# A change to a kernel

A Trainium2 kernel in raw Bass. Each change is traced through the code before it is run; then its result is given, and at the end why.

## The inputs

From the reference program:

~~~python
D_MODEL = 1024
BATCH = 1
SEQ = 256
DEPTH = 2
GRID_W = 64
CTX_LEN = 256
EPS = 1e-6
POOL_WINDOWS = (2, 4, 8, 16)
POOL_GROUP = 64
POOL_WIDTH = POOL_GROUP * len(POOL_WINDOWS)
MLA_HEADS = 8
MLA_NOPE = 64
MLA_ROPE = 32
MLA_QK = MLA_NOPE + MLA_ROPE
MLA_V = 64
MLA_Q_RANK = 384
MLA_KV_RANK = 256
MLA_WIDTH = MLA_HEADS * MLA_V
MLA_SCALE = MLA_QK ** -0.5
ROPE_BASE = 10000.0
Q_BLOCK = 128
ML_HEADS = 4
ML_DK = 64
ML_DV = 64
ML_WIDTH = ML_HEADS * ML_DV
ML_CHUNK = 64
NEG_INIT = -1e30
MIX_WIDTH = POOL_WIDTH + MLA_WIDTH + ML_WIDTH
IN_SIZES = (POOL_WIDTH, MLA_Q_RANK, MLA_KV_RANK, MLA_ROPE, ML_WIDTH, ML_WIDTH, ML_WIDTH, ML_WIDTH, 4 * ML_HEADS)
IN_WIDTH = 1968
PEER_HEADS = 8
PEER_KEYS = 128
PEER_EXPERTS = PEER_KEYS * PEER_KEYS
PEER_DKEY = 256
PEER_TOPK = 16
PEER_BLOCK = 128
kernel_name = "hybrid_pool_mla_mlstm_peer_dit"
_drawn_inputs = setup_inputs
def setup_inputs(seed: int = 0) -> dict:
    key = jax.random.key(seed)
    ks = jax.random.split(key, 32)
    nrm = lambda k, shape, s: jax.random.normal(k, shape, jnp.float32) * s
    D = D_MODEL
    i_bias = nrm(ks[20], (DEPTH, 2, ML_HEADS), 0.1)
    f_bias = 3.0 + nrm(ks[21], (DEPTH, 2, ML_HEADS), 0.5)
    gate_bias = jnp.stack([i_bias[:, 0], f_bias[:, 0], i_bias[:, 1], f_bias[:, 1]], axis=1).reshape(DEPTH, 4 * ML_HEADS)
    return {
        "x": nrm(ks[0], (BATCH, SEQ, D), 1.0),
        "c": nrm(ks[1], (BATCH, D), 1.0),
        "ctx": nrm(ks[2], (BATCH, CTX_LEN, D), 1.0),
        "c_ctx": nrm(ks[3], (D,), 1.0),
        "norm1_gain": 1.0 + nrm(ks[4], (DEPTH, D), 0.1),
        "norm2_gain": 1.0 + nrm(ks[5], (DEPTH, D), 0.1),
        "w_ada": nrm(ks[6], (DEPTH, D, 6 * D), 0.5 * D ** -0.5),
        "b_ada": nrm(ks[7], (DEPTH, 6 * D), 0.02),
        "w_in": nrm(ks[8], (DEPTH, D, IN_WIDTH), D ** -0.5),
        "pool_w": nrm(ks[9], (DEPTH, len(POOL_WINDOWS), POOL_GROUP, POOL_GROUP), POOL_GROUP ** -0.5),
        "pool_scale": 1.0 + nrm(ks[10], (DEPTH, POOL_WIDTH), 0.1),
        "mla_q_norm": 1.0 + nrm(ks[11], (DEPTH, MLA_Q_RANK), 0.1),
        "mla_kv_norm": 1.0 + nrm(ks[12], (DEPTH, MLA_KV_RANK), 0.1),
        "w_uq": nrm(ks[13], (DEPTH, MLA_Q_RANK, MLA_HEADS * MLA_QK), MLA_Q_RANK ** -0.5),
        "w_ukv": nrm(ks[14], (DEPTH, MLA_KV_RANK, MLA_HEADS * (MLA_NOPE + MLA_V)), MLA_KV_RANK ** -0.5),
        "q_norm": 1.0 + nrm(ks[15], (DEPTH, MLA_QK), 0.1),
        "k_norm": 1.0 + nrm(ks[16], (DEPTH, MLA_QK), 0.1),
        "ml_gate_bias": gate_bias,
        "ml_out_norm": 1.0 + nrm(ks[17], (DEPTH, ML_HEADS, ML_DV), 0.1),
        "w_out": nrm(ks[18], (DEPTH, MIX_WIDTH, D), MIX_WIDTH ** -0.5),
        "peer_wq": nrm(ks[19], (DEPTH, D, PEER_HEADS * PEER_DKEY), D ** -0.5),
        "peer_subkeys": nrm(ks[22], (DEPTH, PEER_HEADS, 2, PEER_KEYS, PEER_DKEY // 2), (PEER_DKEY // 2) ** -0.5),
        "peer_u": nrm(ks[23], (DEPTH, PEER_EXPERTS, D), D ** -0.5),
        "peer_v": nrm(ks[24], (DEPTH, PEER_EXPERTS, D), 1.0),
    }
def setup_inputs(seed=0):
    import zlib
    import numpy as np
    out = dict(_drawn_inputs(seed))
    spreads = {}
    factors = {'mla_q_norm': 3.724, 'q_norm': 3.897, 'k_norm': 3.409}
    for name, (base, spread) in spreads.items():
        noise = np.random.default_rng([zlib.crc32(name.encode()), seed]).standard_normal(out[name].shape)
        drawn = base * np.exp(spread * noise) if base else spread * noise
        out[name] = jnp.asarray(drawn.astype(out[name].dtype))
    for name, factor in factors.items():
        out[name] = (out[name] * factor).astype(out[name].dtype)
    return out
~~~

## The kernel

This version passes the check below. Parts that the changes do not touch are left out, as marked.

~~~python
from collections import namedtuple
from contextlib import ExitStack
import numpy as np
import concourse.bass as bass
from concourse import mybir
ALU = mybir.AluOpType
ACT = mybir.ActivationFunctionType
AX = mybir.AxisListType
F32 = mybir.dt.float32
I32 = mybir.dt.int32
U32 = mybir.dt.uint32
P = 128
D = 1024
KC = D // P
SEQ = 256
CTX = 256
COLS = SEQ + CTX
DEPTH = 2
# ... lines 19 to 34 left out
HALF = P // 2
WT = 256
BIG = KC * WT
ADA_TILES = 6 * D // WT
# ... lines 39 to 44 stand in the diff
OUT_TILES = D // WT
UQ_COLS = 3 * 384
LAYER_TILES = ADA_TILES + IN_TILES + OUT_TILES + 1
FAST = 7
# ... lines 49 to 82 left out
def rest_at(n):
    return 13 + 2.85 * n
def parts(p):
    return ((0,), (1,)) if alone(p) else ((0, 1),)
def span(ts):
    return slice(P * ts[0], P * ts[-1] + P)
# ... lines 89 to 104 left out
FIRST, HELD = 4, 8
# ... lines 106 to 125 left out
        at = BEHIND_AT + 203
# ... lines 127 to 139 left out
        at = BEHIND_AT + 180
# ... lines 141 to 151 left out
        use = min((u for u in uses(e, out_places) if u[2] <= m < u[3]), key=lambda u: last.get(u, -1))
# ... lines 153 to 164 left out
PB_ADA, PB_G1, PB_G2, PB_PS, PB_QN, PB_KVN, PB_GI, PB_GF = 0, 48, 56, 64, 66, 69, 71, 72
PB_QG, PB_KG, PB_ML = 73, 73 + QK, 73 + 2 * QK
PB = PB_ML + MH * MD
C_ID, C_ONE = 0, 128
C_MASK = 256
C_INV = C_MASK + DIRS * 384
C_COS = C_INV + 2 * 256
C_SIN = C_COS + 32
# ... lines 173 to 179 stand in the diff
        at = BASE[p]
        uses = []
        for t in range(IN_TILES):
            own = [n for n, g in enumerate(groups(p)) if g[2] == t]
# ... lines 184 to 194 left out
    fast = [(0, "ada", j, j - 20, j - 20) for j in range(ADA_FIRST)]
    fast += [(0, "rest", n, rest_at(n), rest_at(n)) for n in range(REST)]
# ... lines 197 to 237 left out
        at = next(part, None)
# ... lines 239 to 243 left out
        at = next(head[2], None)
# ... lines 245 to 250 left out
    for at in part:
# ... lines 252 to 255 left out
        self.at = next(part, None)
# ... lines 257 to 261 left out
        self.sem = ctx.enter_context(nc.semaphore(name))
        self.counts = counts
        self.starts = [sum(counts[:n]) for n in range(len(counts))]
    def at(self, phase, n):
        assert 0 < n <= self.counts[phase]
        return self.starts[phase] + n
def build(nc, x_in, c_in, par_in, con_in, w_in, wq_in, uq_in, pw_in, uv_tabs, out):
    with ExitStack() as ctx:
        def sb(name, shape, dt=F32):
            return ctx.enter_context(nc.sbuf_tensor(name, shape, dt))
        def sem(name):
            return ctx.enter_context(nc.semaphore(name))
        def signal(name, *counts):
            return Signal(ctx, nc, name, counts)
        bank = [ctx.enter_context(nc.psum_tensor(f"bank{i}", [P, 512], F32)) for i in range(6)]
        acc = ctx.enter_context(nc.psum_tensor("bank67", [P, 1024], F32))
        bank += [acc[:, 0:512], acc[:, 512:1024]]
        b_query, b_aside = bank[5], bank[4]
        xT = sb("xT", [P, KC, COLS])
        hT = sb("hT", [P, 2, KC, SEQ])
# ... lines 282 to 288 stand in the diff
        rms = sb("rms", [P, SEQ])
        gcol = sb("gcol", [P, 2, 4, 8])
        gst = sb("gst", [P, 4])[0:8]
        rowss = sb("rowss", [P, 3, 8])
        mden = sb("mden", [P, 3, 16])
        asm = sb("asm", [P, 2, 4])
        fast = sb("fast", [P, FAST, BIG])
        back = sb("back", [P, BACK, BIG])
        qring = sb("qring", [P, 2, KC + 1, P])
        hrow = sb("hrow", [P, 3, D])
        diag = sb("diag", [P, DIAGS, HALF])
        keysA = sb("keysA", [P, 2, 2, 2, PKEYS])
        keysB = sb("keysB", [P, 4, 2, 2, PKEYS])
        cand = sb("cand", [P, 896])
        s2 = sb("s2", [P, 256])
        pq = sb("pq", [P, 2, SEQ])
        yrow = sb("yrow", [P, D])
        topv = sb("topv", [P, 2, 2, PTOP])
        topiu = sb("topiu", [P, 2, 2, PTOP], U32)
        bi = sb("bi", [P, PTOP], U32)
        araw = sb("araw", [P, 2, QUAD])
        gact = sb("gact", [P, QUAD])
        coef = sb("coef", [P, QUAD])
        bv = sb("bv", [P, 2, QUAD])
        wts = sb("wts", [P, 2, QUAD])
        idx = sb("idx", [P, 2, QUAD], I32)
# ... lines 315 to 320 stand in the diff
        def part(off, a, b=None, c=None):
            if b is None:
                return mix[:, off:off + a]
# ... lines 324 to 356 left out
        ident = con[:, C_ID:C_ID + P]
        ones = con[:, C_ONE:C_ONE + P]
        ones8 = con[0:8, C_ONE:C_ONE + 1].to_broadcast([8, SEQ])
        masks = con[:, C_MASK:C_MASK + DIRS * 384].rearrange("p (e j) -> p e j", e=2)
        inv = con[:, C_INV:C_INV + 512].rearrange("p (c j) -> p c j", c=2)
# ... lines 362 to 368 stand in the diff
        def slot(e, m):
            region, place = RINGS[e][m][0]
            if region == "fast":
# ... lines 372 to 376 left out
            return hT[:, 1, :, :].rearrange("p k c -> p (k c)")
# ... lines 378 to 381 left out
        def own_h(p):
            return hT[:, PHASES[p][1], :, :]
        def cols(p):
            s = PHASES[p][1]
            return slice(s * SEQ, (s + 1) * SEQ)
        def tile_cols(p, t):
            o = PHASES[p][1] * SEQ + t * P
            return slice(o, o + P)
        def own_cols(p, j):
            ts = parts(p)[j]
            o = PHASES[p][1] * SEQ
            return slice(o + P * ts[0], o + P * ts[-1] + P)
# ... lines 394 to 406 left out
        back_landed = [sem(f"back_landed{i}") for i in range(BACK)]
        query_landed = [sem(f"query_landed{i}") for i in range(8)]
        places = sorted({entry[0] for table in RINGS for entry in table})
# ... lines 410 to 418 stand in the diff
        norms = [3 + n if n else 2 for n in ends]
        squares_ = [13 + KC * n if n else 10 for n in ends]
        chans = [KC + KC * n for n in ends]
# ... lines 422 to 426 left out
        sq_ready, sq_used = signal("sq_ready", *squares_), signal("sq_used", *squares_)
        ms_ready, rt_ready = signal("ms_ready", *norms), signal("rt_ready", *norms)
        hx_ready, h_ready = signal("hx_ready", *chans), signal("h_ready", *chans)
        in_mm, in_evac = signal("in_mm", *ng), signal("in_evac", *ng)
        pad_done = signal("pad_done", 1, 1, 1, 1)
        lnf_ready, gm_ready = signal("lnf_ready", 1, 1, 1, 1), signal("gm_ready", 1, 1, 1, 1)
        em_ready = signal("em_ready", *when(1))
        zr_mm, zr_evac = signal("zr_mm", 1, 1, 1, 1), signal("zr_evac", 1, 1, 1, 1)
        gt_mm, gc_ready = signal("gt_mm", 1, 1, 1, 1), signal("gc_ready", 1, 1, 1, 1)
        zn_ready = signal("zn_ready", *[5 if w else 2 for w in full])
        pool_ready, pool_mm, pool_out = signal("pool_ready", *when(1)), signal("pool_mm", *when(1)), signal("pool_out", *when(1))
        st_mm, marg_ready, mE_ready = signal("st_mm", *when(MH)), signal("marg_ready", *when(MH)), signal("mE_ready", *when(MH))
        mP_ready, sc_mem = signal("mP_ready", *when(2 * MH)), signal("sc_mem", *when(MH))
        num_mm, num_evac = signal("num_mm", *when(MH)), signal("num_evac", *when(MH))
        hq_ready, hsq_ready, hss_ready, hrt_ready = (signal(n, *when(1)) for n in ("hq_ready", "hsq_ready", "hss_ready", "hrt_ready"))
        ml_ready, mt_mm, mt_evac = signal("ml_ready", *when(1)), signal("mt_mm", *when(1)), signal("mt_evac", *when(1))
        qk_mm, row_evac = signal("qk_mm", *ni2), signal("row_evac", *ni2)
        row_ready, rss_ready, rsq_ready, rown_ready = (signal(n, *ni) for n in ("row_ready", "rss_ready", "rsq_ready", "rown_ready"))
        tr_mm, tr_evac = signal("tr_mm", *ni2), signal("tr_evac", *ni2)
        sc_mm, smax, e_done, p_ready = (signal(n, *when(16)) for n in ("sc_mm", "smax", "e_done", "p_ready"))
        pt_mm, pt_ready, pv_mm = (signal(n, *when(16)) for n in ("pt_mm", "pt_ready", "pv_mm"))
        attn_out = signal("attn_out", *when(8))
        out_mm, x_mid = signal("out_mm", *[KC * n for n in ends]), signal("x_mid", *[KC * n for n in ends])
# ... lines 450 to 452 left out
        pq_mm, pq_ready, psc_mm, keys_ready = (signal(n, *[len(asks) for asks in ASKS]) for n in ("pq_mm", "pq_ready", "psc_mm", "keys_ready"))
        top_done, idx_ready = signal("top_done", *each(PH)), signal("idx_ready", *each(PH))
        hr_mm, hr_ready = signal("hr_mm", *each(4)), signal("hr_ready", *each(4))
        sub_ready, ex_ready, w_ready = (signal(n, *each(QUADS)) for n in ("sub_ready", "ex_ready", "w_ready"))
        dotted, diag_ready, v_used = (signal(n, *each(SLOTS)) for n in ("dotted", "diag_ready", "v_used"))
        y_ready, yt_mm, x_part = signal("y_ready", *each(1)), signal("yt_mm", *each(2)), signal("x_part", *each(2))
# ... lines 459 to 485 left out
        def spent(p, kind, n):
            if kind == "ada":
                return ada_mm, ada_mm.at(0, n + 1)
            if kind == "rest":
                return rest_mm, rest_mm.at(0, n + 1)
# ... lines 491 to 508 left out
        def _(sp):
            def load(dst, kind, p, n, landed_):
                if kind == "uq":
                    sp.dma_start(dst[:, 0:UQ_COLS], uq_in[2 * PHASES[p][0] + n]).then_inc(landed_, 16)
                else:
                    sp.dma_start(dst, weight_rows(p, kind, n)).then_inc(landed_, 16)
            sp.dma_start(cT, c_in).then_inc(c_loaded, 16)
            sp.dma_start(con[:, :], con_in).then_inc(con_loaded, 16)
# ... lines 517 to 556 left out
        def _(g):
            def gather(e, m):
                Q, n = divmod(m, QUAD)
# ... lines 560 to 573 left out
        def _(a):
            steps = [0]
            def link(ins):
                steps[0] += 1
                ins.then_inc(act_step, 1)
                a.wait_ge(act_step, steps[0])
            def square(p, n, src, cs=slice(0, SEQ)):
                if n >= 2:
                    a.wait_ge(sq_used.sem, sq_used.at(p, n - 1))
                a.activation(sq[:, n % 2, cs], src, ACT.Square).then_inc(sq_ready.sem, 1)
            def root(p, n, cs=slice(0, SEQ)):
# ... lines 585 to 604 stand in the diff
                a.wait_ge(hx_ready.sem, hx_ready.at(p, which * KC + k + 1))
                h = own_h(p)[:, k, cs]
                a.activation(h, h, ACT.Identity, scale=A[:, l, k, s:s + 1],
                             bias=modT[:, l, shift + k, s:s + 1]).then_inc(h_ready.sem, 1)
# ... lines 609 to 623 left out
            def projected(p):
                l, s, whole = PHASES[p]
                kT, vr, mk, v1 = own(p)
                for g, (name, n, t) in enumerate(groups(p)):
                    yield in_at(g) + 3
                    a.wait_ge(in_mm.sem, in_mm.at(p, g + 1))
                    src = bank[g % 2]
                    if name == "gate":
                        a.activation(gi, src[0:8, 0:SEQ], ACT.Identity, bias=par[0:8, l, PB_GI:PB_GI + 1])
                        a.activation(gf, src[32:40, 0:SEQ], ACT.Identity, bias=par[0:8, l, PB_GF:PB_GF + 1])
                        ins = a.activation(zkc[64:64 + ROPE, :], src[64:64 + ROPE, 0:SEQ], ACT.Copy)
                    if name == "zkv":
                        ins = a.activation(zkvT[:, n, :], src[:, 0:SEQ], ACT.Copy)
                    if name == "mk":
                        ins = a.activation(mk[:, n, :], src[:, 0:SEQ], ACT.Copy)
                    if name == "pool":
                        if n == 0:
                            a.wait_ge(pad_done.sem, pad_done.at(p, 1))
                        ins = a.activation(pu[:, n, PAD:PAD + SEQ], src[:, 0:SEQ], ACT.Copy)
                    if name == "zq":
                        ins = a.activation(zqT[:, n, :], src[:, 0:SEQ], ACT.Copy)
                    if name == "v":
                        ins = a.activation(v1[:, n, :, 0:MD], src[:, 0:WT].rearrange("p (h d) -> p h d", h=MH), ACT.Copy)
                    if name == "mq":
                        ins = a.activation(mqT[:, n, :], src[:, 0:SEQ], ACT.Copy, scale=MD ** -0.5)
                    if name == "o":
                        ins = a.activation(osig[:, n, :], src[:, 0:WT], ACT.Sigmoid)
                    ins.then_inc(in_evac.sem, 1)
            def gates(p):
# ... lines 653 to 660 left out
                a.activation(zkr, bank[2][:, 0:2 * ROPE].rearrange("p (t r) -> p t r", t=2), ACT.Copy).then_inc(zr_evac.sem, 1)
# ... lines 662 to 668 left out
                a.activation(gcol[:, 0:nq, 2 * s:2 * s + 2, :], bank[2][:, 0:nq * 16].rearrange("p (q t r) -> p q t r", q=nq, t=2),
                             ACT.Copy).then_inc(gc_ready.sem, 1)
# ... lines 671 to 713 left out
            def numbers(p):
                for h in range(MH):
                    yield TIMES[p].ml + TIMES[p].ml_step * h + TIMES[p].num + 2
                    a.wait_ge(num_mm.sem, num_mm.at(p, h + 1))
                    a.activation(numS[:, :, :, h, :], memory_banks(p)[3][:, 0:260].rearrange("p (q e d) -> p q e d", q=2, e=2),
                                 ACT.Copy).then_inc(num_evac.sem, 1)
# ... lines 720 to 727 left out
                a.activation(own_h(p)[:, 6:8, :], memory_banks(p)[3].rearrange("p (c j) -> p c j", c=2), ACT.Copy).then_inc(mt_evac.sem, 1)
# ... lines 729 to 761 left out
            def row_turned(p):
                kT, vr, mk, v1 = own(p)
                qT = qTs[alone(p)]
                for j, (t, what) in enumerate(items(p)):
                    yield row_at(p, j) + 11
                    for f in range(2):
                        a.wait_ge(tr_mm.sem, tr_mm.at(p, 2 * j + f + 1))
                        a.activation((qT if what == "q" else kT)[0:QK, 4 * f:4 * f + 4, t * P:(t + 1) * P],
                                     bank[2 + f][0:QK, :].rearrange("p (h j) -> p h j", h=4), ACT.Copy).then_inc(tr_evac.sem, 1)
# ... lines 771 to 783 left out
            def prob_turned(p):
                n, pt = chunks(p), rows_of(p)[4]
                for j in range(8):
                    for f in range(2):
# ... lines 788 to 792 left out
                        a.activation(pt[:, f, 0:n, :], bank[2][:, 0:n * P].rearrange("p (j q) -> p j q", q=P), ACT.Copy).then_inc(pt_ready.sem, 1)
# ... lines 794 to 809 left out
            def asked(e, n):
# ... lines 811 to 813 left out
                src = bank[3] if n < HELD and n % 2 else b_query
                cs = span(ASKS[e][n][1])
                a.activation(pq[:, n % 2, cs], src[:, cs], ACT.Copy).then_inc(pq_ready.sem, 1)
            def keys(e, n):
                u, ts = ASKS[e][n]
                sx, h, c = u // HC, u % HC // 2, u % 2
                hp, rows = h // 2, slice(HALF * (h % 2), HALF * (h % 2) + HALF)
                a.wait_ge(psc_mm.sem, psc_mm.at(e, n + 1))
                both = b_aside[:, :].rearrange("p (t a n) -> p t a n", t=2, a=2)
                if 0 in ts:
                    if hp >= 2:
                        a.wait_ge(top_done.sem, top_done.at(e, 2 * PH * sx + 2 * (hp - 2) + 2))
                    ins = a.activation(keysA[rows, hp % 2, :, c, :], both[rows, 0, :, :], ACT.Copy)
                if 1 in ts:
                    if sx:
                        a.wait_ge(top_done.sem, top_done.at(e, PH * (2 * sx - 1) + 2 * hp + 2))
                    ins = a.activation(keysB[rows, hp, :, c, :], both[rows, 1, :, :], ACT.Copy)
                ins.then_inc(keys_ready.sem, 1)
            def rows_in(e, i, half, f):
# ... lines 833 to 836 left out
                a.activation(hrow[:, (2 * i + half) % 3, f * 512:(f + 1) * 512], b_aside[:, :], ACT.Copy).then_inc(hr_ready.sem, 1)
# ... lines 838 to 840 left out
            def gated(e, m):
                Q, n = divmod(m, QUAD)
# ... lines 843 to 846 left out
                link(a.activation(coef[:, n:n + 1], gact[:, n:n + 1], ACT.Copy, scale=wts[:, Q % 2, n:n + 1]))
                if m >= DIAGS:
                    a.wait_ge(v_used.sem, v_used.at(e, freed(e, m - DIAGS)))
                a.activation(diag[:, m % DIAGS, :], two, ACT.Copy, scale=coef[:, n:n + 1]).then_inc(diag_ready.sem, 1)
            def sums_out(e, i):
# ... lines 852 to 854 left out
                a.activation(yrow[:, :], acc[:, :], ACT.Copy).then_inc(y_ready.sem, 1)
# ... lines 856 to 869 left out
            def experts(e, behind):
                nt = nts[e]
                answer = {slot_: u for u, slot_ in ASKED[e].items()}
                for m in range(SLOTS * nt):
                    Q, n = divmod(m, QUAD)
                    i, r = divmod(Q, QUADS)
# ... lines 876 to 893 left out
                sums_out(e, nt - 1)
            a.dma_start(xT[:, :, :], x_in).then_inc(loaded, 16)
            a.dma_start(par[:, :, :], par_in).then_inc(loaded, 16)
# ... lines 897 to 903 stand in the diff
            experts(0, Behind(merge(shifted(mixer(1), BEHIND_AT), shifted(mixer(2), SECOND_AT))))
            for _ in mixer(3):
                pass
            experts(1, Behind(merge()))
        @block.vector
        def _(v):
            steps = [0]
            def link(ins):
                steps[0] += 1
                ins.then_inc(dve_step, 1)
                v.wait_ge(dve_step, steps[0])
# ... lines 915 to 923 stand in the diff
                                                op0=ALU.add, op1=ALU.mult))
# ... lines 925 to 940 stand in the diff
                if n == 1 and p:
                    v.wait_ge(hx_ready.sem, hx_ready.starts[p])
                if n == 2:
# ... lines 944 to 948 left out
                v.tensor_scalar(rms[:, cs], norm_bank(n)[:, cs], 1.0 / width, EPS, ALU.mult, ALU.add).then_inc(ms_ready.sem, 1)
            def inverse(p, n, cs=slice(0, SEQ)):
# ... lines 951 to 974 left out
            def gates(p):
# ... lines 976 to 981 left out
                v.tensor_tensor_scan(BB[:, ::-1], ones8, lf[:, ::-1], starts[1], ALU.mult, ALU.add)
                link(v.tensor_tensor_scan(BF, ones8, lf, starts[0], ALU.mult, ALU.add))
# ... lines 984 to 994 left out
                if whole:
                    v.tensor_tensor(BF, BF, MF, ALU.add)
                    link(v.tensor_tensor(BB, BB, MB, ALU.add))
                for j, (f_, b_) in enumerate(((cF, cB), (MF, MB), (BF, BB))[0:3 if whole else 1]):
                    yield at + 3 + j
                    link(v.tensor_scalar(gu, b_, con[0:8, C_DIR + 1:C_DIR + 2], None, ALU.mult))
                    link(v.scalar_tensor_tensor(out=gcm[:, j, :], in0=f_, scalar=con[0:8, C_DIR:C_DIR + 1], in1=gu,
                                                op0=ALU.mult, op1=ALU.add))
                v.sem_inc(gm_ready.sem, 1)
            def low_rank(p):
                l, s, whole = PHASES[p]
                def scaled(z, n, gains):
                    for k in range(n):
                        v.scalar_tensor_tensor(out=z[:, k, :], in0=z[:, k, :], scalar=par[:, l, gains + k:gains + k + 1],
# ... lines 1009 to 1066 left out
            def combine(p):
# ... lines 1068 to 1079 left out
                v.tensor_tensor(hs, hn[:, :, 0, :, :], hn[:, :, 1, :, :], ALU.add).then_inc(hq_ready.sem, 1)
# ... lines 1081 to 1083 left out
                v.tensor_scalar(mden[:, 0, 0:8], mden[:, 0, 0:8], 1.0 / MD, EPS, ALU.mult, ALU.add).then_inc(hss_ready.sem, 1)
# ... lines 1085 to 1092 left out
            def row_norms(p):
                l, s, whole = PHASES[p]
                rowbuf, rowsq, rtmp = rows_of(p)[0:3]
                for j, (t, what) in enumerate(items(p)):
# ... lines 1097 to 1103 left out
                    v.tensor_scalar(rowss[:, 0, :], rowss[:, 0, :], 1.0 / QK, EPS, ALU.mult, ALU.add).then_inc(rss_ready.sem, 1)
# ... lines 1105 to 1148 left out
            def residual(p, j):
                l, s, whole = PHASES[p]
                cs = span(parts(p)[j])
                for k in range(KC):
# ... lines 1153 to 1155 left out
                    v.scalar_tensor_tensor(out=x, in0=bank[k % 2][:, cs], scalar=modT[:, l, 16 + k, s:s + 1], in1=x,
                                           op0=ALU.mult, op1=ALU.add).then_inc(x_mid.sem, 1)
# ... lines 1158 to 1173 left out
            def top_keys(e, H, c, half_step):
# ... lines 1175 to 1183 left out
                else:
                    if c:
                        v.sem_inc(top_done.sem, 1)
                    link(v.max(tv[:, 8:16], s2[:, 0:P]))
                    mark(v.max_index(ti[:, 8:16], tv[:, 8:16], s2[:, 0:P]))
            def choose(e, H, step):
# ... lines 1190 to 1196 left out
                if step == 0:
                    v.tensor_copy(tf, topiu[:, H % 2, :, :])
                    link(v.tensor_tensor(c3, topv[:, H % 2, 0, :].unsqueeze(2).to_broadcast([P, PTOP, PTOP]),
                                         topv[:, H % 2, 1, :].unsqueeze(1).to_broadcast([P, PTOP, PTOP]), ALU.add))
# ... lines 1201 to 1212 left out
                if step == 3:
                    mark(v.tensor_tensor(eq, cand[:, 832:864].rearrange("p (c s) -> p c s", c=2).unsqueeze(3).to_broadcast([P, 2, PTOP, PTOP]),
                                         iota16.unsqueeze(1).unsqueeze(1).to_broadcast([P, 2, PTOP, PTOP]), ALU.is_equal))
                if step == 4:
                    mark(v.tensor_tensor(eq, eq, tf.unsqueeze(2).to_broadcast([P, 2, PTOP, PTOP]), ALU.mult))
                if step == 5:
                    link(v.tensor_reduce(cand[:, 864:896], cand[:, 256:768].rearrange("p (s j) -> p s j", j=PTOP), AX.X, ALU.add))
                    to = idx[:, Q % 2, :].rearrange("p (k a) -> p a k", a=2)[:, half, :]
                    v.scalar_tensor_tensor(out=to, in0=cand[:, 864:880], scalar=float(PKEYS),
                                           in1=cand[:, 880:896], op0=ALU.mult, op1=ALU.add).then_inc(idx_ready.sem, 1)
# ... lines 1223 to 1234 left out
            def gate_weights(e, Q):
# ... lines 1236 to 1238 left out
                link(v.tensor_reduce(esum[:, 0, :], b3, AX.X, ALU.add))
                link(v.reciprocal(esum[:, 1, :], esum[:, 0, :]))
                v.tensor_tensor(w3, b3, esum[:, 1, :].unsqueeze(2).to_broadcast([P, 2, PTOP]), ALU.mult).then_inc(w_ready.sem, 1)
            def dot(e, m):
                Q, n = divmod(m, QUAD)
# ... lines 1244 to 1250 left out
            def add_experts(e, i, f):
                t = TILES[e][i]
                v.wait_ge(yt_mm.sem, yt_mm.at(e, 2 * i + f + 1))
                for j in range(4):
                    k = 4 * f + j
                    x = xT[:, k, t * P:(t + 1) * P]
                    ins = v.scalar_tensor_tensor(out=x, in0=b_aside[:, j * P:(j + 1) * P], scalar=modT[:, e, 40 + k, t // 2:t // 2 + 1],
                                                 in1=x, op0=ALU.mult, op1=ALU.add)
# ... lines 1259 to 1264 left out
            def experts(e, behind):
                nq = QUADS * nts[e]
                for Q in range(nq):
                    i, r = divmod(Q, QUADS)
                    for n in range(QUAD):
# ... lines 1270 to 1275 left out
                            if n == 25:
                                gate_weights(e, Q + 1)
                        if r == 0 and i and n in (6, 10):
                            add_experts(e, i - 1, (n - 6) // 4)
# ... lines 1280 to 1286 stand in the diff
            for _ in mixer(3):
                pass
            experts(1, Behind(merge()))
        @block.tensor
        def _(t_):
            def weight(p, kind, n):
                ring, s, uses = PLACES[(p, kind, n)]
                t_.wait_ge((fast_landed if ring == "fast" else back_landed)[s], 16 * uses)
                return (fast if ring == "fast" else back)[:, s, :]
            def wide(p, kind, n):
# ... lines 1297 to 1344 stand in the diff
            def norm1(p):
                for k in range(KC):
                    yield k // 2 + 2
# ... lines 1348 to 1350 left out
            def projections(p):
                for g, (name, n, tile) in enumerate(groups(p)):
                    first = g == 0 or groups(p)[g - 1][2] != tile
                    for step, (k0, k1) in enumerate(((0, 3), (3, 6), (6, 8))):
                        yield in_at(g) + step
                        if step == 0 and first:
                            w = wide(p, "in", tile)
                        if step == 0 and g >= 2:
                            t_.wait_ge(in_evac.sem, in_evac.at(p, g - 1))
                        for k in range(k0, k1):
                            if g == 0:
                                t_.wait_ge(h_ready.sem, h_ready.at(p, k + 1))
                            if name in ("v", "o"):
                                mm = t_.matmul(bank[g % 2][:, 0:WT], own_h(p)[:, k, n * P:(n + 1) * P], w[:, k, :],
# ... lines 1365 to 1402 left out
            def pooling(p):
# ... lines 1404 to 1407 left out
                for c in range(2):
                    for f in range(2):
                        half = slice(64 * f, 64 * f + 64)
                        mm = t_.matmul(bank[2][half, c * SEQ:(c + 1) * SEQ], poolw[half, c, :], pa_[half, c, PAD:PAD + SEQ], start=True, stop=True)
                mm.then_inc(pool_mm.sem, 1)
            def memory_scores(p):
                for h in range(MH):
                    at = TIMES[p].ml + TIMES[p].ml_step * h
                    yield at
                    f, c = slice(64 * (h % 2), 64 * (h % 2) + 64), h // 2
# ... lines 1418 to 1582 left out
            def query(e, n, k0, k1):
# ... lines 1584 to 1592 left out
                dst = bank[3] if n < HELD and n % 2 else b_query
# ... lines 1594 to 1657 left out
            def experts(e, behind):
# ... lines 1659 to 1661 left out
                for m in range(SLOTS * nt):
                    i, n = divmod(m, SLOTS)
# ... lines 1664 to 1687 left out
            for _ in merge(ada(), ada_rest(), mixer(0)):
# ... lines 1689 to 1693 left out
def constants():
    con = np.zeros((P, CB), np.float32)
    con[:, C_ID:C_ID + P] = np.eye(P)
    con[:, C_ONE:C_ONE + P] = 1.0
    key = np.arange(P)[:, None]
    query = np.arange(-P, SEQ)[None, :]
    for e, allowed in enumerate((query >= key, query <= key)):
        con[:, C_MASK + e * 384:C_MASK + (e + 1) * 384] = np.where(allowed, 0.0, NEG)
    t = np.arange(SEQ)
    for g, w in enumerate(WINDOWS):
        n = np.clip(t + w // 2, 0, SEQ) - np.clip(t - w // 2, 0, SEQ)
        o = C_INV + (g // 2) * 256
        con[(g % 2) * 64:(g % 2) * 64 + 64, o:o + 256] = 1.0 / n
    per = ROPE // 2
    freqs = np.float32(ROPE_BASE) ** (-np.arange(0, per, 2, dtype=np.float32) / np.float32(per))
    row = (t // GRID_W).astype(np.float32)
    col = (t % GRID_W).astype(np.float32)
    ang = np.concatenate([row[:, None] * freqs, col[:, None] * freqs], axis=-1)
    con[:, C_COS:C_COS + 32] = np.cos(ang).reshape(2, P, 16).transpose(1, 0, 2).reshape(P, 32)
    con[:, C_SIN:C_SIN + 32] = np.sin(ang).reshape(2, P, 16).transpose(1, 0, 2).reshape(P, 32)
    con[0:4, C_DIR] = 1.0
# ... lines 1715 to 1721 stand in the diff
    import concourse.bacc as _bacc
    from concourse.bass_utils import run_bass_kernel_spmd as _run
    i = {k: np.asarray(v) for k, v in inputs.items()}
    f32 = np.float32
    def chan(a, n):
        return a.reshape(n, P).T
    x_in = np.concatenate([i["x"][0], i["ctx"][0]], axis=0).T.reshape(KC, P, COLS).transpose(1, 0, 2)
    c_in = np.stack([i["c"][0], i["c_ctx"]], axis=-1).reshape(KC, P, 2).transpose(1, 0, 2)
    par = np.zeros((P, DEPTH, PB), f32)
    tiles = np.zeros((DEPTH, LAYER_TILES, P, BIG), f32)
    wq = np.zeros((DEPTH, HC, P, KC + 1, P), f32)
    for l in range(DEPTH):
        par[:, l, PB_ADA:PB_ADA + 48] = chan(i["b_ada"][l], 48)
        par[:, l, PB_G1:PB_G1 + 8] = chan(i["norm1_gain"][l], 8)
        par[:, l, PB_G2:PB_G2 + 8] = chan(i["norm2_gain"][l], 8)
        par[:, l, PB_PS:PB_PS + 2] = chan(i["pool_scale"][l], 2)
        par[:, l, PB_QN:PB_QN + 3] = chan(i["mla_q_norm"][l], 3)
        par[:, l, PB_KVN:PB_KVN + 2] = chan(i["mla_kv_norm"][l], 2)
        gb = i["ml_gate_bias"][l].reshape(4, MH)
        par[0:4, l, PB_GI], par[4:8, l, PB_GI] = gb[0], gb[2]
        par[0:4, l, PB_GF], par[4:8, l, PB_GF] = gb[1], gb[3]
        par[:, l, PB_QG:PB_QG + QK] = i["q_norm"][l]
        par[:, l, PB_KG:PB_KG + QK] = i["k_norm"][l]
        par[:, l, PB_ML:PB_ML + MH * MD] = i["ml_out_norm"][l].reshape(-1)
        w = i["w_in"][l]
        g = w[:, 1952:1968].reshape(D, 4, MH)
        gate = np.zeros((D, P), f32)
# ... lines 1749 to 1753 left out
        wi = np.concatenate([gate, zkv, mk, pool, zq, mv, mq, o], axis=1)
        at = 0
        for m in (i["w_ada"][l], wi, i["w_out"][l]):
            n = m.shape[1] // WT
            tiles[l, at:at + n] = m.reshape(KC, P, n, WT).transpose(2, 1, 0, 3).reshape(n, P, BIG)
# ... lines 1759 to 1766 left out
    def put(name, a):
        a = np.ascontiguousarray(a)
        arrays[name + "_dram"] = a
        return nc.dram_tensor(name + "_dram", a.shape, mybir.dt.from_np(a.dtype), kind="ExternalInput").ap()
    args = [put("x", x_in), put("c", c_in), put("par", par), put("con", constants()),
            put("w", tiles.reshape(DEPTH * LAYER_TILES, P, BIG)), put("wq", wq.reshape(DEPTH * HC, P, (KC + 1) * P)),
            put("uq", uq.reshape(DEPTH * 2, P, UQ_COLS)), put("pw", pw)]
    args.append([put(f"uv{l}", np.concatenate([i["peer_u"][l], i["peer_v"][l]], axis=1)) for l in range(DEPTH)])
# ... lines 1775 to 1777 left out
    return np.ascontiguousarray(r.results[0]["out_dram"].transpose(2, 1, 0)).reshape(1, SEQ, D)
~~~

## The check

Each version is built for the chip and then run in the instruction-level simulator with its race detector on. The run must end, and the outputs must be finite and agree with the reference within bounds. A version can fail by a data race, a semaphore race, a deadlock, NaN or inf, wrong values, a read of memory that it has not written, or a refusal by the build. The simulator fills memory that was never written with NaN and refuses most reads of bytes that still belong to an earlier tile.

## Change 1, to the kernel above

~~~diff
--- before.py
+++ after.py
@@ -39,6 +39,9 @@
 ADA_FIRST = 2 * D // WT
 REST_OF = (ADA_TILES - ADA_FIRST, ADA_TILES)
 REST = sum(REST_OF)
+GROUP = 8
+BLOCKS = 2 * GROUP
+REST_GROUPS = REST // GROUP
 STRIPS = 4
 STRIP = P // STRIPS
 IN_TILES = 8
@@ -173,7 +176,7 @@
 C_DIR = C_SIN + 32
 C_IOTA = C_DIR + 2
 C_SEL = C_IOTA + 16
-C_TWO = C_SEL + 2
+C_TWO = C_SEL + BLOCKS
 CB = C_TWO + HALF
 def main_loads():
     def mixer(p):
@@ -282,7 +285,6 @@
         con = sb("con", [P, CB])
         par = sb("par", [P, DEPTH, PB])
         poolw = sb("poolw", [P, 2, PGROUP])
-        cS = sb("cS", [P, KC, STRIP])
         modT = sb("modT", [P, DEPTH, 48, 2])
         A1 = sb("A1", [P, DEPTH, KC, 2])
         A2 = sb("A2", [P, DEPTH, KC, 2])
@@ -315,6 +317,7 @@
         esum = sb("esum", [P, 3, 2])
         yflat, kflat = yrow[:, :], keysB[:, :, :, :, :].rearrange("p a b c n -> p (a b c n)")
         hflat = hrow[:, :, :].rearrange("p b d -> p (b d)")
+        spread = hT[:, 0, :, 0:STRIP + BLOCKS - 2]
         modrow = keysA[:, 0, :, :, :].rearrange("p b c n -> p b (c n)")
         cT = pq[:, 0, 0:2 * KC].rearrange("p (k s) -> p k s", k=KC)
         mix = sb("mix", [P, 12624])
@@ -362,7 +365,7 @@
         cos = con[:, C_COS:C_COS + 32].rearrange("p (t f) -> p t f", t=2)
         sin = con[:, C_SIN:C_SIN + 32].rearrange("p (t f) -> p t f", t=2)
         iota16 = con[:, C_IOTA:C_IOTA + 16]
-        select = con[:, C_SEL:C_SEL + 2]
+        select = con[:, C_SEL:C_SEL + BLOCKS]
         two = con[:, C_TWO:C_TWO + HALF]
         more_q = part(W, 4, KC + 1, P)
         sixth_q, seventh_q = part(3072, KC + 1, P), part(5448, KC + 1, P)
@@ -410,9 +413,8 @@
         landed = {place: sem(f"landed_{place[0]}{place[1]}") for place in places}
         cs_clear, cs_ready, s_out = sem("cs_clear"), sem("cs_ready"), sem("s_out")
         dve_step, act_step = sem("dve_step"), sem("act_step")
-        ada_mm, ada_row, ada_tr = signal("ada_mm", ADA_FIRST), signal("ada_row", ADA_FIRST), signal("ada_tr", ADA_FIRST)
-        rest_mm, rest_row, rest_tr = signal("rest_mm", REST), signal("rest_row", REST), signal("rest_tr", REST)
-        rest_scaled = sem("rest_scaled")
+        ada_mm, ada_row, ada_tr = signal("ada_mm", ADA_FIRST), signal("ada_row", 1), signal("ada_tr", 1)
+        rest_mm, rest_row, rest_tr = signal("rest_mm", REST), signal("rest_row", REST_GROUPS), signal("rest_tr", REST_GROUPS)
         mod_ready = signal("mod_ready", 1, 1)
         full = [whole for l, s, whole in PHASES]
         ends = [len(parts(p)) if full[p] else 0 for p in range(4)]
@@ -585,20 +587,16 @@
                 a.wait_ge(ms_ready.sem, ms_ready.at(p, n))
                 a.activation(rms[:, cs], rms[:, cs], ACT.Sqrt).then_inc(rt_ready.sem, 1)
             def ada_rows():
-                l = 0
-                for j in range(ADA_FIRST):
-                    yield 2 * j - 7.5
-                    a.wait_ge(ada_mm.sem, ada_mm.at(l, j + 1))
-                    if j >= 2:
-                        a.wait_ge(ada_tr.sem, ada_tr.at(l, j - 1))
-                    a.activation(modrow[:, j % 2, :], bank[4 + j % 2][:, 0:WT], ACT.Copy).then_inc(ada_row.sem, 1)
+                yield 2 * ADA_FIRST - 9.5
+                a.wait_ge(ada_mm.sem, ada_mm.at(0, ADA_FIRST))
+                a.activation(modrow[:, 1, :], bank[4][:, 0:WT], ACT.Copy).then_inc(ada_row.sem, 1)
             def rest_rows():
-                for n in range(REST):
-                    yield rest_at(n) + 1
-                    a.wait_ge(rest_mm.sem, rest_mm.at(0, n + 1))
-                    if n >= 2:
-                        a.wait_ge(rest_tr.sem, rest_tr.at(0, n - 1))
-                    a.activation(modrow[:, n % 2, :], bank[5][:, 0:WT], ACT.Copy).then_inc(rest_row.sem, 1)
+                for g in range(REST_GROUPS):
+                    yield rest_at(GROUP * g + GROUP - 1) + 1
+                    a.wait_ge(rest_mm.sem, rest_mm.at(0, GROUP * g + GROUP))
+                    if g:
+                        a.wait_ge(rest_tr.sem, rest_tr.at(0, g))
+                    a.activation(modrow[:, g % 2, :], bank[5][:, 0:WT], ACT.Copy).then_inc(rest_row.sem, 1)
             def modulate(p, which, k, cs=slice(0, SEQ)):
                 l, s, whole = PHASES[p]
                 A, shift = ((A1, 0), (A2, 24))[min(which, 1)]
@@ -897,7 +895,7 @@
             a.dma_start(poolw[:, :, :], pw_in[0]).then_inc(poolw_loaded, 16)
             a.wait_ge(c_loaded, 16)
             a.wait_ge(cs_clear, 1)
-            link(a.activation(cS[:, :, 0:2], cT, ACT.Silu))
+            link(a.activation(spread[:, :, BLOCKS - 2:BLOCKS], cT, ACT.Silu))
             a.sem_inc(cs_ready, 1)
             for _ in merge(ada_rows(), rest_rows(), mixer(0)):
                 pass
@@ -915,9 +913,11 @@
             def mark(ins):
                 steps[0] += 1
                 ins.then_inc(dve_step, 1)
-            def modulation(l, m0, m1, src, scales):
-                link(v.tensor_tensor(modT[:, l, m0:m1, :], src[:, 2 * m0:2 * m1].rearrange("p (b s) -> p b s", s=2),
-                                     par[:, l, PB_ADA + m0:PB_ADA + m1].unsqueeze(2).to_broadcast([P, m1 - m0, 2]), ALU.add))
+            def modulation(l, m0, src, scales):
+                for b in range(2):
+                    ins = v.tensor_tensor(modT[:, l, m0 + b:m0 + BLOCKS:2, :], src[:, b * BLOCKS:(b + 1) * BLOCKS].rearrange("p (j s) -> p j s", s=2),
+                                          par[:, l, PB_ADA + m0 + b:PB_ADA + m0 + BLOCKS:2].unsqueeze(2).to_broadcast([P, GROUP, 2]), ALU.add)
+                link(ins)
                 for A, sc, g_ in scales:
                     link(v.scalar_tensor_tensor(out=A[:, l, :, :], in0=modT[:, l, sc:sc + 8, :], scalar=1.0,
                                                 in1=par[:, l, g_:g_ + 8].unsqueeze(2).to_broadcast([P, 8, 2]),
@@ -925,16 +925,14 @@
             mix_scale, ff_scale = (A1, 8, PB_G1), (A2, 32, PB_G2)
             def first_scales():
                 yield 8.5
-                v.wait_ge(ada_tr.sem, ada_tr.at(0, ADA_FIRST))
-                modulation(0, 0, 16, bank[2], [mix_scale])
+                v.wait_ge(ada_tr.sem, ada_tr.at(0, 1))
+                modulation(0, 0, bank[2], [mix_scale])
                 v.sem_inc(mod_ready.sem, 1)
-                yield rest_at(REST_OF[0]) - 1
-                v.wait_ge(rest_tr.sem, rest_tr.at(0, REST_OF[0]))
-                modulation(0, 16, 48, bank[5][:, WT - 32:], [ff_scale])
-                v.sem_inc(rest_scaled, 1)
-                yield rest_at(REST) + 1
-                v.wait_ge(rest_tr.sem, rest_tr.at(0, REST))
-                modulation(1, 0, 48, bank[5][:, WT + 64:], [mix_scale, ff_scale])
+                for g in range(REST_GROUPS):
+                    yield rest_at(GROUP * g + GROUP) + 0.5
+                    v.wait_ge(rest_tr.sem, rest_tr.at(0, g + 1))
+                    l, m0 = divmod(BLOCKS * (g + ADA_FIRST // GROUP), 48)
+                    modulation(l, m0, bank[5][:, WT + 2 * BLOCKS * g:], ([mix_scale], [], [ff_scale])[m0 // BLOCKS])
                 v.sem_inc(mod_ready.sem, 1)
             def mean(p, n, squares_used, width, cs=slice(0, SEQ)):
                 v.wait_ge(sq_used.sem, sq_used.at(p, squares_used))
@@ -1280,7 +1278,7 @@
                         behind.run(Q * QUAD + n)
                 for f in range(2):
                     add_experts(e, nts[e] - 1, f)
-            v.memset(cS[:, :, :], 0.0).then_inc(cs_clear, 1)
+            v.memset(spread, 0.0).then_inc(cs_clear, 1)
             for _ in merge(mixer(0), first_scales()):
                 pass
             experts(0, Behind(merge(shifted(mixer(1), BEHIND_AT), shifted(mixer(2), SECOND_AT))))
@@ -1297,48 +1295,34 @@
                 return weight(p, kind, n).rearrange("p (k c) -> p k c", k=KC)
             def strip(k):
                 return slice(STRIP * (k % STRIPS), STRIP * (k % STRIPS + 1))
+            def conditions(j):
+                return slice(BLOCKS - 2 - 2 * j, BLOCKS - 2 - 2 * j + STRIP)
+            def ada_tile(dst, j, w):
+                for k in range(KC):
+                    mm = t_.matmul(dst[strip(k), 0:WT], spread[:, k, conditions(j)], w[:, k, :],
+                                   start=(j == 0 and k < STRIPS), stop=(j == GROUP - 1 and k >= KC - STRIPS))
+                return mm
             def ada():
-                def turn(j):
-                    t_.wait_ge(ada_row.sem, ada_row.at(0, j + 1))
-                    for b in range(2):
-                        o = (2 * j + b) * 2
-                        mm = t_.matmul(bank[2][:, o:o + 2], modrow[:, j % 2, b * P:(b + 1) * P], select, start=True, stop=True)
-                    mm.then_inc(ada_tr.sem, 1)
-                for j in range(ADA_FIRST + 1):
+                for j in range(ADA_FIRST):
                     yield 2 * j - 8
-                    if j < ADA_FIRST:
-                        w = wide(0, "ada", j)
-                        if j >= 2:
-                            t_.wait_ge(ada_row.sem, ada_row.at(0, j - 1))
-                        for k in range(KC):
-                            mm = t_.matmul(bank[4 + j % 2][strip(k), 0:WT], cS[:, k, :], w[:, k, :], start=(k < STRIPS), stop=(k >= KC - STRIPS))
-                        mm.then_inc(ada_mm.sem, 1)
-                    if j:
-                        turn(j - 1)
+                    ada_tile(bank[4], j, wide(0, "ada", j)).then_inc(ada_mm.sem, 1)
+                yield 2 * ADA_FIRST - 8
+                t_.wait_ge(ada_row.sem, ada_row.at(0, 1))
+                for b in range(2):
+                    mm = t_.matmul(bank[2][:, b * BLOCKS:(b + 1) * BLOCKS], modrow[:, 1, b * P:(b + 1) * P], select, start=True, stop=True)
+                mm.then_inc(ada_tr.sem, 1)
             def ada_rest():
-                def turn(n):
-                    t_.wait_ge(rest_row.sem, rest_row.at(0, n + 1))
-                    for b in range(2):
-                        o = WT + 2 * (2 * n + b)
-                        mm = t_.matmul(bank[5][:, o:o + 2], modrow[:, n % 2, b * P:(b + 1) * P], select, start=True, stop=True)
-                    mm.then_inc(rest_tr.sem, 1)
                 for n in range(REST):
-                    if n == REST_OF[0]:
-                        yield rest_at(n) - 1.5
-                        turn(n - 1)
+                    g, j = divmod(n, GROUP)
                     yield rest_at(n)
-                    if n and n != REST_OF[0]:
-                        turn(n - 1)
-                    if n == REST_OF[0]:
-                        t_.wait_ge(rest_scaled, 1)
-                    w = wide(0, "rest", n)
-                    if n == 0:
-                        t_.wait_ge(ada_row.sem, ada_row.at(0, ADA_FIRST))
-                    for k in range(KC):
-                        mm = t_.matmul(bank[5][strip(k), 0:WT], cS[:, k, :], w[:, k, :], start=(k < STRIPS), stop=(k >= KC - STRIPS))
-                    mm.then_inc(rest_mm.sem, 1)
-                yield rest_at(REST)
-                turn(REST - 1)
+                    ada_tile(bank[5], j, wide(0, "rest", n)).then_inc(rest_mm.sem, 1)
+                    if j == GROUP - 1:
+                        yield rest_at(n + 1) - 0.5
+                        t_.wait_ge(rest_row.sem, rest_row.at(0, g + 1))
+                        for b in range(2):
+                            o = WT + BLOCKS * (2 * g + b)
+                            mm = t_.matmul(bank[5][:, o:o + BLOCKS], modrow[:, g % 2, b * P:(b + 1) * P], select, start=True, stop=True)
+                        mm.then_inc(rest_tr.sem, 1)
             def sum_square(p, n, first, last, cs=slice(0, SEQ), norm=1):
                 t_.wait_ge(sq_ready.sem, sq_ready.at(p, n + 1))
                 t_.matmul(norm_bank(norm)[:, cs], ones, sq[:, n % 2, cs], start=first, stop=last).then_inc(sq_used.sem, 1)
@@ -1715,7 +1699,7 @@
     con[4:8, C_DIR + 1] = 1.0
     con[:, C_IOTA:C_IOTA + 16] = np.arange(16)
     for j in range(STRIPS):
-        con[STRIP * j, C_SEL] = con[STRIP * j + 1, C_SEL + 1] = 1.0
+        con[STRIP * j:STRIP * j + BLOCKS, C_SEL:C_SEL + BLOCKS] = np.eye(BLOCKS)
     con[:, C_TWO:C_TWO + HALF] = np.tile(np.eye(HALF), (2, 1))
     return con
 def kernel(**inputs):
~~~

### Trace

1. Hunks in order.
 - Constants: `GROUP = 8`, `BLOCKS = 16`, `REST_GROUPS = REST // GROUP`.
 - `C_TWO` moves up by 14 columns, so `con` grows by 14 floats.
 - `cS` is dropped. `spread` is a view of `hT[:, 0, :, 0:46]`. `select` becomes 16 columns wide.
 - `ada_row`, `ada_tr`, `rest_row` and `rest_tr` now count groups. `rest_scaled` is removed.
 - ScalarE: `ada_rows` and `rest_rows` copy once per group from banks 4 and 5 into `modrow`. Silu writes `spread[:, :, 14:16]`.
 - VectorE: `modulation` handles 16 blocks with stepped slices. `first_scales` runs once per group. The memset covers `spread`.
 - TensorE: `ada_tile` accumulates eight tiles in one bank, and turns happen once per group.
 - `constants` writes a 16x16 identity in each strip.

2. Counts. `ADA_FIRST` = 2048/256 = 8 and `ADA_TILES` = 24, so `REST_OF` = (16, 24), `REST` = 40 and `REST_GROUPS` = 5. The first eight tiles make one group. SBUF loses 8*32*4 = 1024 bytes per partition and gains 56, so space closes.

3. Do the shifted windows place the tiles correctly? `conditions(j)` is `slice(14-2j, 46-2j)`. At j=0 it is 14:46, with the conditions in stationary columns 0 and 1. At j=3 it is 8:40, columns 6 and 7. At j=7 it is 0:32, columns 14 and 15. The width is always 32 and the end stays within 46. Tile j therefore fills rows 2j and 2j+1 of each strip and adds zero to the others.

4. Are the zeros written? `v.memset(spread, 0.0)` covers all 46 columns for all eight k. Silu waits on `cs_clear`, writes columns 14:16 through `link`, then increments `cs_ready`. The tensor queue's wait on `cs_ready` is in lines left out, and the diff does not touch it.

5. Accumulation flags. `start` holds at j=0 for k=0..3, once per 32-partition quadrant. The Trainium skill's PSUM page says the first matmul of a group clears the bits over its bank and quadrants, and later ones add. k=4..7 and j=1..7 add. `stop` comes at j=7 for k=4..7. Nothing else in these generators writes bank 4 between ada tiles. In `ada_rest`, the turns into bank 5 with `start=True` come only after a group has closed, and the next group starts fresh.

6. Turn and layout. A turn computes `modrow[:, x, b*P:(b+1)*P].T @ select`. `select` is the identity on rows 32s..32s+15 of each strip, so output column 2j+s is the four-strip sum for tile j, block b, condition s. `modulation` takes `src[:, 16b:16b+16]` as (j s) and writes `modT[:, l, m0+b:m0+16:2, :]`, which is block m0+2j+b. Each slice has eight entries; at m0=32, b=1 it is 33:48:2. The bias slice matches.

7. Group index. `divmod(16*(g+1), 48)` gives (0,16), (0,32), (1,0), (1,16), (1,32) for g=0..4. The scale lists are [], ff, mix, [], ff. Mix needs 8:16 and ff needs 32:40, and both are present by then. The source starts at 256+32g; at g=4 it is 384:416, in bounds. The values are right.

8. Only the second add of `modulation` is linked. Does a scale read the first one early? The queue is FIFO, and the link waits for the second add before the scale is issued. The vector page says the semaphore, or one intervening DVE op, removes the stale read. Closed.

9. `modrow` reuse. Ada uses half 1 and rest g=0 uses half 0. g=1 writes half 1 after `rest_tr` reaches 1. That increment sits on a matmul after the ada turn, and the TensorE page says matmuls complete in program order. g=2 waits for 2, and so on. Closed.

10. The wait `ada_row.at(0, ADA_FIRST)` before n=0 is gone. Ada no longer writes bank 5, so nothing is left to guard there. Bank 4 is read once, after `ada_mm` reaches 8.

11. Is `spread` overwritten while rest tiles read it, up to time 13+2.85*39, about 124? `own_h(p)` is `hT[:, PHASES[p][1]]`, and `PHASES` is left out. Phase 0 must use half 1. The printed `slot` returns half 1 as a gather place. The non-whole phase 2 follows on from experts(0), which suggests that context comes first. This cannot be settled fully here, so no fault is claimed. Phase 1 writes half 0 after the vector queue has waited for the last `rest_tr`.

12. ScalarE reading bank 5 against TensorE writing it. After tile n=7, `rest_rows` copies `bank[5][:, 0:256]` and increments `rest_row` to 1. The turn waits for 1 before writing columns 256:288, and tile n=8 follows in the same generator. Closed.

13. VectorE reading bank 5 against TensorE writing it. At g=0 the turn increments `rest_tr` to 1. VectorE does `v.wait_ge(rest_tr.sem, rest_tr.at(0, 1))` and reads `bank[5][:, 256:288]` in two adds. TensorE goes on to n=8: `ada_tile(bank[5], 0, wide(0, "rest", 8))`, which writes `bank[5][strip(k), 0:256]` in all four quadrants. Which wait puts this write after the read? Between the turn and this tile the generator has only the weight wait in `weight` and no wait on VectorE. The old `t_.wait_ge(rest_scaled, 1)`, which stood before the first layer 1 tile, is removed.

14. Could another wait order them? The weights' DMA frees on a TensorE signal. The read is placed at `rest_at(8)+0.5` = 36.3 and the tile at 35.8, so a mixer wait between turn and tile would have to ask for a vector result traced after the read. The tile is not ordered before the read either, since `rest_tr` is incremented before the tile. The pair is open both ways, and again at g=1, 2 and 3.

15. The bytes differ: 256:288 read, 0:256 written. The PSUM page says that a TensorE write and a VectorE read of one bank and quadrant collide even at disjoint columns, and that they must be guarded by bank and quadrant. In the old code the layer 0 read covered columns 256:320 and later turns began at 320, so `rest_scaled` had no byte overlap to protect, only the bank.

16. Deadlock. ScalarE g waits for tile 8g+7, the turn waits for ScalarE, and VectorE waits for the turn. No cycle appears. `mod_ready` still gets two increments.

17. Weighing. Layout, zeros, flags and counts hold. The fault met first is at g=0: VectorE's `modulation` reads bank 5 while the first tile of the next group writes that bank with nothing between them. It holds on every schedule as a missing order. The forecast is a PSUM bank conflict. The remaining doubt is whether the check reports conflicts on disjoint columns.

Verdict before the run: it fails with a data race (chance of passing: 22 in 100).

### Result

The version failed with a data race.

~~~text
PsumBankConflict: PSUM bank conflict (core 0): DVE READ(bank5) and the earlier PE WRITE(bank5) both use PSUM bank 5, partitions 0-31, and nothing orders them: the earlier instruction is PE instruction #217 and engine DVE is only synchronized with PE instructions through #212.
Prior Instruction I-16264 :  PE Matmult out=[dt.float32@bank5_set:[[512, 32], [1, 256]]] in=[dt.float32@fast_set+5120:[[14336, 128], [1, 256]], dt.float32@hT_set+1038:[[4096, 128], [1, 32]]] start_tensor_calc=False stop_tensor_calc=False tile_size=(128, 32) tile_position=(0, 0) 
Current Instruction I-10612 : DVE TensorTensor wait:S[rest_tr]>=1 out=[dt.float32@modT_set+32:[[192, 128], [4, 8], [1, 2]]] in=[dt.float32@bank5_set+256:[[512, 128], [1, 16]], dt.float32@par_set+16:[[1042, 128], [2, 8], [0, 2]]] op=AluOpType.add 
~~~

## Trying a fix

Step 13 found this fault. DVE I-10612 is the `b = 0` add at `g = 0`, reading `bank5_set+256` after `rest_tr` reaches 1. PE I-16264, writing 256 columns from `hT_set+1038`, is `ada_tile` at `n = 8`, `k = 4`. DVE is synchronized through PE #212, not #217.

~~~diff
--- before.py
+++ after.py
@@ -416,4 +416,5 @@
         ada_mm, ada_row, ada_tr = signal("ada_mm", ADA_FIRST), signal("ada_row", 1), signal("ada_tr", 1)
         rest_mm, rest_row, rest_tr = signal("rest_mm", REST), signal("rest_row", REST_GROUPS), signal("rest_tr", REST_GROUPS)
+        rest_scaled = signal("rest_scaled", REST_GROUPS)
         mod_ready = signal("mod_ready", 1, 1)
         full = [whole for l, s, whole in PHASES]
@@ -930,8 +931,9 @@
                 v.sem_inc(mod_ready.sem, 1)
                 for g in range(REST_GROUPS):
-                    yield rest_at(GROUP * g + GROUP) + 0.5
+                    yield rest_at(GROUP * g + GROUP) - 0.25
                     v.wait_ge(rest_tr.sem, rest_tr.at(0, g + 1))
                     l, m0 = divmod(BLOCKS * (g + ADA_FIRST // GROUP), 48)
                     modulation(l, m0, bank[5][:, WT + 2 * BLOCKS * g:], ([mix_scale], [], [ff_scale])[m0 // BLOCKS])
+                    v.sem_inc(rest_scaled.sem, 1)
                 v.sem_inc(mod_ready.sem, 1)
             def mean(p, n, squares_used, width, cs=slice(0, SEQ)):
@@ -1316,4 +1318,6 @@
                     g, j = divmod(n, GROUP)
                     yield rest_at(n)
+                    if g and j == 0:
+                        t_.wait_ge(rest_scaled.sem, rest_scaled.at(0, g))
                     ada_tile(bank[5], j, wide(0, "rest", n)).then_inc(rest_mm.sem, 1)
                     if j == GROUP - 1:
~~~

Each later group's first tile now waits for the linked reads of bank 5, at all four boundaries. The read moves to 0.25 before that tile and 0.25 after the turn, so the new wait points to an earlier place. The main risk is a deadlock through a left-out mixer wait that runs against the placing, or a hidden fault over `spread` in `hT` half 0, which rests on the left-out `PHASES`. Both look less likely than a pass. Chance of passing: 83 in 100.

The patched version passed the check.

The run confirms that the order closes the reported conflict without a deadlock, though the patched version was not run on a chip. The patch cures the fault and gives up the overlap of each later group's first tile with `modulation`. The increment follows any scale too, which reads no PSUM; one right after `link(ins)` in `modulation`, made for the rest groups alone, would suffice. The moved yield was not tested alone. The doubts about mixer waits and `PHASES` concerned left-out lines.

## Why change 1 failed

The deciding rule is in the Trainium skill's PSUM page: accesses by two engines are to be kept apart by bank and quadrant, not by address. Before the change, `t_.wait_ge(rest_scaled, 1)` held the first layer 1 tile behind the layer 0 read. The last read followed the final turn, with no later tile in that generator.

On a chip (not run), overlapping accesses raise `PSUM_COLLISION` and can return wrong read data, disjoint columns included. A tile issued right after the turn makes overlap likely.

The trace in hindsight. Steps 13 to 15 decided it, and their numbers recount correctly: 35.8 and 36.3, 256:288 against 0:256, and the old read 256:320.

Step 11 rested on the left-out `PHASES` and guessed at the phase order. Its sentence on phase 2 does not hold as written: the printed call runs `mixer(2)` inside `experts(0, Behind(...))`, not after it, and whether that phase is whole is not printed. Step 4 rested on an unprinted `cs_ready` wait, and step 14 on unseen mixer waits.

The message confirms step 14 for the pair at `g = 0` and settles the closing doubt about disjoint columns; it does not report the later boundaries. The patched version keeps `spread`, the window shifts, the flags and the layout, so its pass settles the doubts of steps 4 and 11 in the simulator.

To carry over. When several results share one PSUM bank and a change regroups the work, list every pair of accesses by two engines to one bank and quadrant and find what orders the pair, even where the columns are disjoint. A removed semaphore may have guarded only the bank.
